# A change to a kernel

A Trainium2 kernel in raw Bass. Each change is traced through the code before it is run; then its result is given, and at the end why.

## The inputs

From the reference program:

~~~python
D_MODEL = 1024
BATCH = 1
SEQ = 512
DEPTH = 1
MEM_LEN = 256
HG_HEADS = 4
HG_KEY_DIM = 128
HG_VAL_DIM = 128
HG_KW = HG_HEADS * HG_KEY_DIM
HG_VW = HG_HEADS * HG_VAL_DIM
HG_CHUNK = 64
ATT_Q_HEADS = 8
ATT_KV_HEADS = 2
ATT_GROUP = ATT_Q_HEADS // ATT_KV_HEADS
ATT_HEAD_DIM = 64
ATT_QW = ATT_Q_HEADS * ATT_HEAD_DIM
ATT_KVW = ATT_KV_HEADS * ATT_HEAD_DIM
WINDOW = 128
ATT_BLOCK = 128
ROPE_THETA = 500000.0
ROT_DIM = ATT_HEAD_DIM // 4
MEM_HEADS = 4
MEM_HEAD_DIM = D_MODEL // MEM_HEADS
D_FF = 2816
CONV_WIDTH = 3
NORM_EPS = 1e-6
IN_SPLITS = (HG_KW, HG_KW, HG_KW, HG_VW, HG_VW, ATT_QW, ATT_KVW, ATT_KVW, D_MODEL, D_MODEL)
IN_COLS = sum(IN_SPLITS)
SPLIT_IDX = [int(c) for c in np.cumsum(IN_SPLITS)[:-1]]
DEPTH_2 = 2
N_EVEN = (DEPTH_2 + 1) // 2
N_ODD = DEPTH_2 // 2
POOL_WINDOWS = (2, 4, 8, 16)
POOL_GROUPS = len(POOL_WINDOWS)
POOL_DIM = D_MODEL // 2
POOL_GROUP_DIM = POOL_DIM // POOL_GROUPS
MLA_HEADS = 8
QK_NOPE_DIM = D_MODEL // 16
Q_BLOCK = 128
def setup_inputs(seed=0):
    out = dict(first_inputs(seed))
    for name, value in second_inputs(seed + 1).items():
        if name != "x":
            out[name + "_2"] = value
    return out
def setup_inputs(seed=0):
    import zlib
    import numpy as np
    out = dict(_drawn_inputs(seed))
    spreads = {}
    factors = {'norm_mix': 3.517,
     'hg_norm': 5.359,
     'attn_sink': 64.0,
     'norm_mem': 8.0,
     'norm_mem_kv': 8.0,
     'norm_ffn': 2.682,
     'conv_b': 7.71,
     'a_q_a_norm_2': 8.0,
     'a_kv_a_norm_2': 5.766,
     'a_q_head_norm_2': 8.0,
     'a_k_head_norm_2': 8.0,
     'ffn2_norm_2': 7.688,
     'a_pool_scale_2': 7.448}
    for name, (base, spread) in spreads.items():
        noise = np.random.default_rng([zlib.crc32(name.encode()), seed]).standard_normal(out[name].shape)
        drawn = base * np.exp(spread * noise) if base else spread * noise
        out[name] = __import__('jax').numpy.asarray(drawn.astype(out[name].dtype))
    for name, factor in factors.items():
        out[name] = (out[name] * factor).astype(out[name].dtype)
    return out
~~~

## The kernel

This version passes the check below. Parts that the changes do not touch are left out, as marked.

~~~python
from contextlib import ExitStack
import numpy as np
import concourse.bass as bass
from concourse import mybir
F32 = mybir.dt.float32
F32R = mybir.dt.float32r
U8 = mybir.dt.uint8
I32 = mybir.dt.int32
ALU = mybir.AluOpType
ACT = mybir.ActivationFunctionType
AX = mybir.AxisListType
P = 128
S = 512
D = 1024
KT = D // P
MEM = 256
FF = 2816
FT = FF // P
HEADS = 4
HK = 128
BLK = S // P
WIN_HEADS, WIN_KV, WIN_D = 8, 2, 64
WIN_TILES = WIN_HEADS // 2
MEM_HEADS, MEM_D = 4, 256
MLA_HEADS, MLA_NOPE, MLA_ROPE, MLA_V = 8, 64, 32, 64
MLA_QK = MLA_NOPE + MLA_ROPE
Q_LORA, KV_LORA, POOL = 384, 256, 512
# ... lines 28 to 31 left out
PHASES = [
# ... lines 33 to 36 left out
    ("a_in", 5, 10), ("mla", 3, 20), ("a_out", 4, 8),
# ... lines 38 to 42 left out
C0, T0 = {}, {}
_c = _t = 0
for _name, _n, _m in PHASES:
    C0[_name], T0[_name] = _c, _t
    _c, _t = _c + _n, _t + _m
CHUNKS = _c
RESIDUALS = ["mix_out", "mem_o", "down0", "down1", "a_out", "down2", "down3", "c_out", "down4"]
R0 = {name: KT * i for i, name in enumerate(RESIDUALS)}
N0 = {name: i for i, name in enumerate(RESIDUALS)}
COL = {}
_at = 0
for _name, _n in [("norm_mix", 8), ("norm_mem", 8), ("norm_mem_kv", 8), ("norm_ffn", 8), ("final_norm", 8),
                  ("ffn1_0", 8), ("ffn1_1", 8), ("mix_0", 8), ("mix_1", 8), ("ffn2_0", 8), ("ffn2_1", 8),
                  ("hg_norm", 4), ("conv_b", 22), ("conv_w0", 22), ("conv_w1", 22), ("conv_w2", 22),
                  ("q_a_norm", 3), ("kv_a_norm", 2), ("q_head", 1), ("k_head", 1), ("k_rope", 1), ("eps_qk", 1), ("pool_scale", 4),
                  ("cc_w0", 8), ("cc_w1", 8), ("cc_w2", 8), ("sink", 8), ("lb0", 8), ("lb1", 8),
                  ("inv_freq", 1), ("rot_sign", 1), ("eps", 1), ("eps_sq", 1), ("both", 8), ("root", 8)]:
    COL[_name] = _at
    _at += _n
# ... lines 62 to 68 stand in the diff
NCONST = _at
def row(tensor, i):
    if isinstance(i, int):
        return tensor[:, i, :]
# ... lines 73 to 77 left out
def free(ap, offset, dims):
    return bass.AP(tensor=ap.tensor, offset=ap.offset + offset, ap=[ap.ap[0]] + dims)
def build(nc, stream, x_in, mem_in, pos_in, par_in, const_in, out):
    ctx = ExitStack()
    with ctx:
# ... lines 83 to 88 left out
        def place(name, offset, shape, dt=F32):
            return nc.alloc_sbuf_tensor_at(name, shape, dt, offset=offset)
# ... lines 91 to 94 left out
        def hid(tile):
            return HID + TILE * tile
# ... lines 97 to 107 left out
        par = place("par", take(4 * NPAR), [P, NPAR])
        const2 = place("const2", take(4 * 2 * P), [P, 2 * P])
        ident, ones = const2[:, 0:P], const2[:, P:2 * P]
# ... lines 111 to 133 left out
        KC = [sq, ssum]
        A = [place(f"A{e}", hid(40) if e == 0 else TMP, [P, BLK, S]) for e in range(2)]
# ... lines 136 to 143 left out
        band, perm1 = wa_const[:, 0:384], wa_const[:, 384:512]
# ... lines 145 to 176 left out
        lat = place("lat", hid(5), [P, 6, S])
# ... lines 178 to 181 left out
        pl_hi = place("pl_hi", hid(21), [P, 4, S], F32R)
        pl_lo = place("pl_lo", hid(25), [P, 4, S], F32R)
        win = place("win", hid(36), [P, 7, PAD + S])
# ... lines 185 to 199 stand in the diff
        l_pT = [place(f"l_pT{e}", hid(14 + 3 * e), [P, 3, S]) for e in range(2)]
        o_t = [place(f"o_t{e}", hid(6 + e), [P, BLK, P]) for e in range(2)]
        cc_hi = place("cc_hi", hid(0), [P, KT, S], F32R)
# ... lines 203 to 207 left out
        ps = nc.alloc_psum_tensor("ps", [P, 8, S], F32)
# ... lines 209 to 213 left out
        acc_evac = sem("acc_evac")
# ... lines 215 to 247 left out
        rope2_landed, lat_sq, lat_stat, lat_std, lat_recip, lat_n, lat_hi_ready, lat_ready = (
            sem("rope2_landed"), sem("lat_sq"), sem("lat_stat"), sem("lat_std"), sem("lat_recip"), sem("lat_n"), sem("lat_hi_ready"), sem("lat_ready"))
        u_pad, pool_step, pl_hi_ready, pl_ready, mla_tile, cat0_hi, cat0_ready = (
            sem("u_pad"), sem("pool_step"), sem("pl_hi_ready"), sem("pl_ready"), sem("mla_tile"), sem("cat0_hi"), sem("cat0_ready"))
        mla_const, t5_ready, kr_sum, kr_copied = sem("mla_const"), sem("t5_ready"), sem("kr_sum"), sem("kr_copied")
        hd_sq, hd_stat, hd_std, hd_rstd = sem("hd_sq"), sem("hd_stat"), sem("hd_std"), sem("hd_rstd")
        rq_turned = sem("rq_turned")
        hd_rhi_ready, hd_rsplit, la_spread, la_norm = sem("hd_rhi_ready"), sem("hd_rsplit"), sem("la_spread"), sem("la_norm")
# ... lines 256 to 261 left out
        def pc(name, i, n=1):
            k = COL[name] + i
            return par[:, k:k + n] if isinstance(k, int) else par[:, bass.ds(k, n)]
        def cc(name, n):
            return const_in[:, CCOL[name]:CCOL[name] + n]
        UPS = {f"up{i}": i for i in range(5)}
        FOLLOWED = {
            "mix_out": "norm_mem", "mem_o": "norm_ffn", "down0": "both", "down1": "mix_0",
            "a_out": "ffn2_0", "down2": "ffn1_1", "down3": "mix_1", "c_out": "ffn2_1", "down4": None}
        SCALE = {"mix_out": 1.0, "mem_o": 1.0, "down0": 1.0, "down1": 0.5, "a_out": 1.0, "down2": 0.5, "down3": 0.5,
                 "c_out": 1.0, "down4": 0.5}
        XR0, _n = {}, 0
        for name in RESIDUALS:
            XR0[name] = KT + _n
            _n += KT if FOLLOWED[name] else 0
        STATS = ["mix_out", "mem_o", "down0", "renorm", "down1", "a_out", "down2", "down3", "c_out"]
        NS0 = {name: 1 + i for i, name in enumerate(STATS)}
        MLA_LAST = [7, 12, 19]
        def mla_done(engine, i):
            if i in MLA_LAST:
                engine.wait_ge(chunk_done, C0["mla"] + MLA_LAST.index(i) + 1)
# ... lines 283 to 288 stand in the diff
        TURNED_OF = {b: range(max(b - 1, 0), min(b + 2, BLK)) for b in range(BLK)}
        WINDOW_BANKS = [[2, 3, 4], [0, 1, 5]]
        WINDOW_AT = {1: (0, 0), 2: (1, 0), 0: (2, 0), 3: (2, 2 * P)}
# ... lines 292 to 314 left out
        def _(sp):
            def load(c, slot):
                src = stream[c] if isinstance(c, int) else stream[bass.ds(c, 1)].rearrange("a p n -> p (a n)")
                sp.dma_start(stage[slot][:, :], src).then_inc(landed[slot], 16)
# ... lines 319 to 336 left out
        def _(act):
            def split_hi(c):
# ... lines 339 to 345 left out
                act.activation(w_hi[slot][:, :], stage[slot][:, :], ACT.Copy).then_inc(hi_ready, 1)
            def stat(n, bias_scale=1.0 / D):
                act.wait_ge(stat_done, n + 1)
                act.activation(ssum[:, :], ps[:, 4, :], ACT.Sqrt, bias=pc("eps", 0), scale=bias_scale).then_inc(std_ready, 1)
            def residual(name):
                r0, t0, c0 = XR0[name], T0[name], C0[name]
                gain = FOLLOWED[name]
                per = 6 if name.startswith("down") else 2
                def step(it):
                    for pair in range(2):
                        for k in range(per // 2):
                            split_hi((c0 + 2 + pair * (per // 2) + k, it * per))
                        for e in range(2):
                            m = 2 * pair + e
                            if gain:
                                act.wait_ge(acc_evac, it * 4 + t0 + m + 1)
                                act.activation(row(x_hi, it * 4 + m), row(h, it * 4 + m), ACT.Copy,
                                               scale=pc(gain, it * 4 + m)).then_inc(x_hi_ready, 1)
                            if name == "down0":
                                act.wait_ge(both_ss, past(it * 4 + m))
                                act.activation(sq_b[:, e, :], row(h, it * 4 + m), ACT.Square,
                                               scale=pc("root", it * 4 + m)).then_inc(both_sq, 1)
# ... lines 368 to 372 left out
            def up(name):
                c0, t0, f0, conv = C0[name], T0[name], FT * UPS[name], name == "up0"
                def step(it):
                    split_hi((c0 + 2, it * 2))
                    for e in range(2):
# ... lines 378 to 380 left out
                        else:
                            act.wait_ge(acc_evac, it * 4 + t0 + e + 1)
                            act.activation(gate_b[:, e, 1:1 + S], gate_b[:, e, 1:1 + S], ACT.Silu).then_inc(silu_ready, 1)
                    split_hi((c0 + 3, it * 2))
                    for e in range(2):
                        act.wait_ge(prod_ready, it * 2 + f0 + e + 1)
                        act.activation(row(f_hi, it * 2 + e), up_b[:, e, :], ACT.Copy).then_inc(f_hi_ready, 1)
                walk(act, FT // 2, step)
            act.dma_start(par[:, :], par_in).then_inc(par_landed, 16)
            act.dma_start(const2[:, :], const_in[:, 0:2 * P]).then_inc(par_landed, 16)
            def first_piece(c, i):
                at = slice(i * S, (i + 1) * S)
                act.activation(w_hi[c][:, at], stage[c][:, at], ACT.Copy).then_inc(hi_ready if i == 3 else first_hi, 1)
# ... lines 394 to 482 left out
            def exponentials(v):
                j, p = v // 2, v % 2
                act.wait_ge(wa_max, 2 * v + 2)
                for n in range(BLK):
                    b, c = WINDOW_AT[n]
                    w = len(WINDOW_OF[n]) * P
                    act.activation(w_s[p][:, b, c:c + w], ps[:, WINDOW_BANKS[p][b], c:c + w], ACT.Exp,
                                   bias=small[:, 4 * p + n:4 * p + n + 1], accum_out=small[:, 8 + 4 * p + n:9 + 4 * p + n])
                act.activation(small[:, 16 + 4 * p:20 + 4 * p], small[:, 4 * p:4 * p + 4], ACT.Exp,
                               bias=pc("sink", j + 4 * p)).then_inc(wa_exp, 1)
            def turned(v):
                p = v % 2
                act.wait_ge(wa_turned, v + 1)
                act.activation(w_pT[p][:, 2, :], ps[:, WINDOW_BANKS[p][2], :], ACT.Copy).then_inc(wa_pT_act, 1)
            def out_hi(j):
                act.wait_ge(wa_back, j + 1)
                act.activation(att_hi[:, j, :], ps[:, 7, :], ACT.Copy).then_inc(wa_hi, 1)
# ... lines 500 to 503 left out
            act.activation(va[:, :, :], ps[:, 7, :].rearrange("p (a n) -> p a n", a=BLK), ACT.Copy).then_inc(va_ready, 1)
# ... lines 505 to 513 left out
            def mem_rounded(a, b):
                for k in range(a, b):
                    act.wait_ge(mem_n, k + 1)
                    act.activation(mem_hi[:, k, :], mem_t[:, k % 2, :], ACT.Copy).then_inc(mem_hi_ready, 1)
            c0 = C0["merge"]
            for j in range(4):
                split_hi((c0 + 2 + j, 0))
                for e in range(2):
                    act.wait_ge(mrg_sum, 2 * j + e + 1)
                    act.activation(mrg_hi[:, 2 * j + e, :], gates(j)[1][:, e, :], ACT.Copy).then_inc(mrg_hi_ready, 1)
# ... lines 524 to 527 left out
            act.activation(mem_r, ps[:, 5, 0:MEM], ACT.Sqrt, bias=pc("eps", 0), scale=1.0 / D).then_inc(mem_std, 1)
            mem_rounded(0, KT)
            residual("mix_out")
            def mem_chunks(name, to):
                c0, t0, n0 = C0[name], T0[name], 0 if name == "mem_k" else 4
                def step(it):
                    for j in range(2):
# ... lines 535 to 537 left out
                        act.activation(to(it * 2 + j), ps[:, b:b + 2, 0:MEM], ACT.Copy).then_inc(mem_kv, 1)
# ... lines 539 to 543 left out
            def q_rounded(u):
# ... lines 545 to 547 left out
                act.activation(qm_hi[u % 2][:, :, :], qm[:, :, :], ACT.Copy).then_inc(qm_hi_ready, 1)
            def exponentials(u):
                e = u % 2
                act.wait_ge(ma_max, u * 2 + 2)
                for n in range(BLK):
                    ins = act.activation(m_p[e][:, n, :], ps[:, 4 + n // 2, (n % 2) * MEM:(n % 2 + 1) * MEM], ACT.Exp,
                                         bias=small[:, 4 * e + n:4 * e + n + 1], scale=MEM_D ** -0.5,
                                         accum_out=small[:, 8 + 4 * e + n:9 + 4 * e + n])
                ins.then_inc(ma_exp, 1)
            def divided(u):
# ... lines 558 to 560 left out
                for n in range(BLK):
                    ins = act.activation(m_p[e][:, n, :], m_p[e][:, n, :], ACT.Copy, scale=small[:, 24 + 4 * e + n:25 + 4 * e + n])
# ... lines 563 to 568 left out
            for u in range(MEM_HEADS):
                more = u + 1 < MEM_HEADS
                act.wait_ge(ma_turned, u + 1)
                act.activation(pm_hi[:, :, :], ps[:, 6:8, :], ACT.Copy).then_inc(pm_hi_ready, 1)
# ... lines 573 to 577 left out
                act.activation(mo_hi[:, 2 * u:2 * u + 2, :], ps[:, 6:8, :], ACT.Copy).then_inc(ma_hi, 1)
# ... lines 579 to 586 left out
            act.wait_ge(stat_done, NS0["down0"] + 1)
            act.activation(both_sum, ps[:, 5, :], ACT.Sqrt, bias=pc("eps_sq", 0), scale=1.0 / D).then_inc(std_ready, 1)
            up("up1")
            stat(NS0["renorm"])
# ... lines 591 to 597 stand in the diff
            split_hi((c0 + 2, 0))
            split_hi((c0 + 3, 0))
            act.wait_ge(rope2_landed, 48)
# ... lines 601 to 615 stand in the diff
                               scale=1.0 / (Q_LORA if i == 0 else KV_LORA)).then_inc(lat_std, 1)
            split_hi((c0 + 5, 0))
            for n, i in enumerate((3, 4, 0, 1, 2)):
                act.wait_ge(lat_n, n + 1)
                act.activation(lat_hi[:, i, :], lat[:, i, :], ACT.Copy).then_inc(lat_hi_ready, 1)
# ... lines 621 to 652 stand in the diff
                act.wait_ge(la_max, 2 * v + 2)
                for n in range(BLK):
                    b, c = CAUSAL_AT[n + 1]
                    w = (n + 1) * P
                    ins = act.activation(l_p[e][:, b, c:c + w], ps[:, 3 * e + b, c:c + w], ACT.Exp, bias=small[:, 4 * e + n:4 * e + n + 1],
                                         scale=rq[:, 8 * n + v:8 * n + v + 1], accum_out=small[:, 8 + 4 * e + n:9 + 4 * e + n])
                ins.then_inc(la_exp, 1)
            def turned(v):
                e = v % 2
                act.wait_ge(la_turned, v + 1)
                act.activation(l_pT[e][:, 1, :], ps[:, 3 * e + 1, :], ACT.Copy).then_inc(la_pT_act, 1)
            def out_hi(pair):
                act.wait_ge(la_back, pair + 1)
                act.activation(cat_hi[1][:, pair, :], ps[:, 7, :], ACT.Copy).then_inc(la_hi, 1)
            exponentials(0)
            for v in range(MLA_HEADS):
                turned(v)
                if v + 1 < MLA_HEADS:
# ... lines 671 to 673 left out
                if 1 <= v < 5:
                    act.activation(cat_hi[0][:, v - 1, :], u_p[:, v - 1, PAD:PAD + S], ACT.Copy).then_inc(cat0_hi, 1)
# ... lines 676 to 687 left out
            def conv_mix(it):
                for j in range(2):
                    for k in range(3):
                        split_hi((c0 + 2 + 3 * j + k, it * 6))
                    for e in range(2):
                        act.wait_ge(cz_ready, it * 4 + 2 * j + e + 1)
                        act.activation(row(cc_hi, it * 4 + 2 * j + e), cv[:, e, :], ACT.Copy).then_inc(cc_hi_ready, 1)
# ... lines 695 to 700 left out
        def _(dve):
            for at_start in (rec_ready, mo_ready, mrg_ready, f_ready):
                dve.sem_inc(at_start, 1)
            def split_lo(c):
# ... lines 705 to 709 left out
                dve.tensor_tensor(w_lo[slot][:, :], stage[slot][:, :], w_hi[slot][:, :].bitcast(F32),
                                  ALU.subtract).then_inc(lo_ready, 1)
            def norm_rstd(n):
                dve.wait_ge(std_ready, n + 1)
                dve.reciprocal(rstd[:, :], ssum[:, :]).then_inc(rstd_ready, 1)
                dve.wait_ge(rstd_ready, n + 1)
            def residual(name):
                r0, t0, c0, n0 = XR0[name], T0[name], C0[name], N0[name]
                gain, scale = FOLLOWED[name], SCALE[name]
                per = 6 if name.startswith("down") else 2
                def step(it):
                    for pair in range(2):
# ... lines 722 to 726 left out
                        for e in range(2):
# ... lines 728 to 731 left out
                            dve.scalar_tensor_tensor(hm, ps[:, (t0 + m) % 4, :], scale, hm, ALU.mult, ALU.add).then_inc(acc_evac, 1)
                        split_lo((last + 2, it * per))
                        for e in range(2):
                            m = 2 * pair + e
                            if gain:
                                dve.wait_ge(x_hi_ready, it * 4 + (r0 + m + 1))
                                dve.scalar_tensor_tensor(row(x_lo, it * 4 + m), row(h, it * 4 + m), pc(gain, it * 4 + m),
                                                         row(x_hi, it * 4 + m).bitcast(F32), ALU.mult, ALU.subtract).then_inc(x_ready, 1)
# ... lines 740 to 744 left out
            def up(name):
                c0, t0, f0, conv = C0[name], T0[name], FT * UPS[name], name == "up0"
                def step(it):
                    dve.wait_ge(chunk_done, it * 2 + (c0 + 1))
                    for e in range(2):
                        dve.tensor_tensor(gate_b[:, e, 1:1 + S], ps[:, (t0 + e) % 4, :], rstd[:, :], ALU.mult).then_inc(acc_evac, 1)
# ... lines 751 to 804 left out
            c0, t0 = C0["qf"], T0["qf"]
# ... lines 806 to 993 left out
            t0 = T0["kv_a"]
# ... lines 995 to 1028 left out
            c0, t0 = C0["merge"], T0["merge"]
# ... lines 1030 to 1056 left out
            def mem_chunks(name, to, hi):
                c0, t0, n0 = C0[name], T0[name], 0 if name == "mem_k" else 4
# ... lines 1059 to 1088 left out
            def denominators(u):
                e = u % 2
                dve.wait_ge(ma_exp, u + 1)
                dve.reciprocal(small[:, 24 + 4 * e:28 + 4 * e], small[:, 8 + 4 * e:12 + 4 * e]).then_inc(ma_den, 1)
# ... lines 1093 to 1098 left out
            for u in range(MEM_HEADS):
# ... lines 1100 to 1103 left out
                dve.tensor_tensor(pm_lo[:, :, :], ps[:, 6:8, :], pm_hi[:, :, :].bitcast(F32), ALU.subtract).then_inc(ma_pT, 1)
# ... lines 1105 to 1109 left out
                for d in range(2):
                    dve.tensor_tensor(mo_lo[:, 2 * u + d, :], ps[:, 6 + d, :], mo_hi[:, 2 * u + d, :].bitcast(F32),
                                      ALU.subtract).then_inc(mo_ready, 1)
# ... lines 1113 to 1123 left out
            dve.reciprocal(rstd[:, :], both_sum).then_inc(rstd_ready, 1)
# ... lines 1125 to 1127 left out
            dve.reciprocal(sq[:, :], ssum[:, :]).then_inc(rstd_ready, 1)
            residual("down1")
            norm_rstd(NS0["down1"])
            c0, t0 = C0["a_in"], T0["a_in"]
            def a_in(j, split=True):
                dve.wait_ge(chunk_done, c0 + j + 1)
                for e in range(2):
                    i = 2 * j + e
                    target = lat[:, i, :] if i < 6 else u_p[:, i - 6, PAD:PAD + S]
                    dve.tensor_tensor(target, ps[:, (t0 + i) % 4, :], rstd[:, :], ALU.mult).then_inc(acc_evac, 1)
# ... lines 1138 to 1141 left out
            dve.wait_ge(rope2_landed, 48)
            dve.wait_ge(acc_evac, t0 + 6)
            dve.scalar_tensor_tensor(t5[:, :], lat[:, 5, :], pc("k_rope", 0), rope[:, :], ALU.mult, ALU.mult).then_inc(t5_ready, 1)
            a_in(3)
            def lat_normed(n, i):
                gain = pc("q_a_norm", i) if i < 3 else pc("kv_a_norm", i - 3)
                dve.scalar_tensor_tensor(lat[:, i, :], lat[:, i, :], gain, lat_r[:, 0 if i < 3 else 1, :], ALU.mult, ALU.mult).then_inc(lat_n, 1)
            def lat_rest(n, i):
                dve.wait_ge(lat_hi_ready, n + 1)
                dve.tensor_tensor(lat_lo[:, i, :], lat[:, i, :], lat_hi[:, i, :].bitcast(F32), ALU.subtract).then_inc(lat_ready, 1)
            dve.wait_ge(lat_std, 1)
            dve.reciprocal(lat_r[:, 1, :], lat_r[:, 1, :]).then_inc(lat_recip, 1)
# ... lines 1154 to 1157 left out
            dve.reciprocal(lat_r[:, 0, :], lat_r[:, 0, :]).then_inc(lat_recip, 1)
# ... lines 1159 to 1163 left out
            a_in(4, False)
            for i in range(3):
                lat_rest(2 + i, i)
            t0 = T0["mla"]
            def mla_evac(i):
                if i < 4:
                    dve.wait_ge(hd_sq, 2 + i)
                elif 8 <= i < 16:
                    dve.wait_ge(hd_sq, i - 2)
                else:
                    mla_done(dve, i)
                src = ps[:, (t0 + i) % 4, :]
                if i < 4:
                    ins = dve.tensor_copy(k_h[0:MLA_NOPE, 2 * i, :], src[0:MLA_NOPE])
                elif i < 8:
                    ins = dve.tensor_copy(v_mla[:, i - 4, :], src)
                elif i < 16:
                    ins = dve.scalar_tensor_tensor(q_h[:, i - 8, :], src, pc("q_head", 0), rope[:, :], ALU.mult, ALU.mult)
                else:
                    ins = dve.tensor_scalar(u_p[:, i - 16, PAD:PAD + S], src, pc("pool_scale", i - 16), None, ALU.mult)
                ins.then_inc(acc_evac, 1)
            def key_normed(v):
                dve.wait_ge(la_spread, v + 1)
                if v == 0:
                    dve.wait_ge(kr_copied, 1)
                dve.scalar_tensor_tensor(k_h[:, v, :], k_h[:, v, :], pc("k_head", 0), ps[:, 6 + v % 2, :], ALU.mult, ALU.mult).then_inc(la_norm, 1)
            for i in range(7):
                mla_evac(i)
# ... lines 1192 to 1204 stand in the diff
                for v in SPREAD_AT[i]:
                    key_normed(v)
                if i == 6:
                    for g in range(4):
                        dve.wait_ge(pl_hi_ready, g + 1)
                        dve.tensor_tensor(pl_lo[:, g, :], u_p[:, g, PAD:PAD + S], pl_hi[:, g, :].bitcast(F32), ALU.subtract).then_inc(pl_ready, 1)
# ... lines 1211 to 1217 stand in the diff
            def maxima(v):
                e = v % 2
                mx, nm, _, _ = cols(e)
                for bank, blocks in enumerate(SCORE_BANKS):
# ... lines 1222 to 1226 left out
                if v == 0:
                    dve.wait_ge(hd_rstd, 2)
                dve.wait_ge(la_max, 2 * v + 1)
                dve.scalar_tensor_tensor(nm, mx, -1.0, free(rq, v, [[MLA_HEADS, BLK]]), ALU.mult, ALU.mult).then_inc(la_max, 1)
            def denominators(v):
# ... lines 1232 to 1235 left out
                dve.reciprocal(rd, d4).then_inc(la_den, 1)
# ... lines 1237 to 1241 left out
            def out_divided(v):
# ... lines 1243 to 1246 left out
                dve.tensor_tensor(o_t[v // 2 % 2][:, :, half:half + MLA_V], ps[:, 6, :].rearrange("p (a n) -> p a n", a=BLK)[:, :, half:half + MLA_V],
                                  free(rd, 0, [[1, BLK], [0, MLA_V]]), ALU.mult).then_inc(la_ot, 1)
            def out_lo(pair):
                dve.wait_ge(la_hi, pair + 1)
                dve.tensor_tensor(cat_lo[1][:, pair, :], ps[:, 7, :], cat_hi[1][:, pair, :].bitcast(F32), ALU.subtract).then_inc(cat1_ready, 1)
            maxima(0)
            maxima(1)
            for v in range(MLA_HEADS):
                denominators(v)
                turned(v)
                if 2 <= v < 6:
                    dve.wait_ge(cat0_hi, v - 1)
                    dve.tensor_tensor(cat_lo[0][:, v - 2, :], u_p[:, v - 2, PAD:PAD + S], cat_hi[0][:, v - 2, :].bitcast(F32), ALU.subtract).then_inc(cat0_ready, 1)
# ... lines 1260 to 1281 left out
            def conv_taps(it, j):
                for e in range(2):
# ... lines 1284 to 1286 left out
                    dve.tensor_scalar(y, u[:, 2:2 + S], pc("cc_w2", f), None, ALU.mult).then_inc(cv_step, 1)
                    dve.wait_ge(cv_step, it * 12 + (6 * j + 3 * e + 1))
                    dve.scalar_tensor_tensor(y, u[:, 1:1 + S], pc("cc_w1", f), y, ALU.mult, ALU.add).then_inc(cv_step, 1)
                    dve.wait_ge(cv_step, it * 12 + (6 * j + 3 * e + 2))
                    dve.scalar_tensor_tensor(y, u[:, 0:S], pc("cc_w0", f), y, ALU.mult, ALU.add).then_inc(cv_step, 1)
            def conv_mix(it):
                for j in range(2):
# ... lines 1294 to 1301 left out
                    for e in range(2):
                        f = it * 4 + 2 * j + e
                        dve.wait_ge(cc_hi_ready, it * 4 + 2 * j + e + 1)
                        dve.tensor_tensor(row(cc_lo, f), cv[:, e, :], row(cc_hi, f).bitcast(F32), ALU.subtract).then_inc(cc_ready, 1)
# ... lines 1306 to 1311 left out
        def _(pool):
            def sums(name):
# ... lines 1314 to 1321 left out
                def own(m):
# ... lines 1323 to 1338 left out
            def up(name):
                t0, f0 = T0[name], FT * UPS[name]
                def step(it):
                    for e in range(2):
                        pool.wait_ge(silu_ready, it * 2 + (f0 + e + 1))
                        pool.wait_ge(acc_evac, it * 4 + (t0 + 2 + e + 1))
# ... lines 1345 to 1350 left out
            def ls_copies(it):
# ... lines 1352 to 1354 left out
                for level in range(1, 9):
                    for e in range(2):
                        w, nb, base, pitch, _ = ls_level(it, level, e)
                        q4 = free(QQ[e][:, :, :], 0, [[2 * w, nb], [S + w, 2], [1, w]])
                        tq = free(base, 1, [[2, nb], [pitch - 1, 2], [0, w]])
# ... lines 1360 to 1371 left out
            acc, square = ssum[:, 0:MEM], sq[:, 0:MEM]
            pool.wait_ge(mem_landed, 16)
            pool.tensor_tensor(acc, mem_raw[:, 0, :], mem_raw[:, 0, :], ALU.mult).then_inc(mem_sq_ready, 1)
            for k in range(1, KT):
                pool.wait_ge(mem_sq_ready, 2 * k - 1)
                pool.tensor_tensor(square, mem_raw[:, k, :], mem_raw[:, k, :], ALU.mult).then_inc(mem_sq_ready, 1)
                pool.wait_ge(mem_sq_ready, 2 * k)
                pool.tensor_tensor(acc, acc, square, ALU.add).then_inc(mem_sq_ready, 1)
# ... lines 1380 to 1385 left out
            for m in range(KT):
                pool.tensor_scalar(h[:, m, :], h[:, m, :], pc("final_norm", m), None, ALU.mult).then_inc(renormed, 1)
# ... lines 1388 to 1391 left out
            pool.wait_ge(renormed, 2 * KT)
            sums("down1")
            pool.wait_ge(chunk_done, C0["a_in"])
# ... lines 1395 to 1403 stand in the diff
                    return u_p[:, g, cut]
                n = slice(g.start, g.stop) if i % 2 else slice(g.start + 3, g.stop + 3)
                return win[:, n, cut]
# ... lines 1407 to 1411 left out
            pool.wait_ge(rope2_landed, 48)
# ... lines 1413 to 1416 left out
            for g in range(4):
# ... lines 1418 to 1420 left out
                pool.tensor_tensor(u, b, u, ALU.subtract).then_inc(pool_step, 1)
# ... lines 1422 to 1441 left out
        def _(pe):
# ... lines 1443 to 1473 left out
            def stat(n):
                pe.wait_ge(ss_ready, 9 * n)
                pe.matmul(ps[:, 4, :], ones, ssum[:, :], start=True, stop=True).then_inc(stat_done, 1)
            def both():
                pe.wait_ge(both_ss, KT + 2)
                pe.matmul(ps[:, 5, :], ones, both_sum, start=True, stop=True).then_inc(stat_done, 1)
            def linear(name, x, ready=None, n=None, before=None, width=S):
                c0, t0 = C0[name], T0[name]
# ... lines 1482 to 1493 left out
            def down(name):
                c0, t0, f0 = C0[name], T0[name], FT * UPS["up" + name[4:]]
# ... lines 1496 to 1543 left out
            def ls_heads(it):
# ... lines 1545 to 1548 left out
                for level in range(LEVELS):
                    w = 1 << (level - 1) if level else 0
                    for e in range(2):
# ... lines 1552 to 1563 left out
                        if level < 8:
                            for b in range(BLK):
                                if level == 0:
                                    lhs, rhs = A[e][:, 3, b * P:(b + 1) * P], A[e][:, 2, b * P:(b + 1) * P]
                                else:
                                    dims = [[2 * w, P // (2 * w)], [S + w, 2], [1, w]]
                                    lhs, rhs = KC[e][:, b * P:(b + 1) * P], free(qq, b * P, dims)
# ... lines 1571 to 1718 left out
            for i in range(2, len(BRANCHES)):
                branch(i)
                if i == 2:
                    pe.wait_ge(mem_sq_ready, 2 * KT - 1)
                    pe.matmul(ps[:, 5, 0:MEM], ones, ssum[:, 0:MEM], start=True, stop=True).then_inc(mem_stat, 1)
# ... lines 1724 to 1796 left out
            c, t = C0["a_in"], T0["a_in"]
# ... lines 1798 to 1804 left out
            for n, i in enumerate((3, 4, 0, 1, 2)):
                pe.wait_ge(lat_sq, 5 if n == 1 else max(i + 1, 4))
                mm = pe.matmul(ps[:, 5 if i < 3 else 6, :], ones, lat_q2[:, i, :], start=(i in (0, 3)), stop=(i in (2, 4)))
                if i in (2, 4):
                    mm.then_inc(lat_stat, 1)
            x_tiles(3, 4, KT)
            x_tiles(4, 0, 4)
            pe.wait_ge(rope2_landed, 48)
# ... lines 1813 to 1825 stand in the diff
                chunk = c + sum(i > m for m in MLA_LAST)
                begin(chunk, t + i, 1)
                bank = (t + i) % 4
                if i < 4:
                    if i == 0:
                        pe.wait_ge(lat_ready, 2)
# ... lines 1832 to 1834 left out
                elif i < 8:
# ... lines 1836 to 1839 left out
                elif i < 16:
                    if i == 8:
                        pe.wait_ge(lat_ready, 5)
# ... lines 1843 to 1847 left out
                    mm = products(ps[:, bank, :], w_at(chunk, 9 * P + (i - 16) * P, P), (pl_hi[:, i - 16, :], pl_lo[:, i - 16, :]), True, True)
                mm.then_inc(chunk_done if i in MLA_LAST else mla_tile, 1)
            def spread(v):
# ... lines 1851 to 1859 stand in the diff
            for i in range(2):
# ... lines 1861 to 1881 stand in the diff
                if v >= 2:
                    pe.wait_ge(la_pT, v - 1)
                    pe.wait_ge(la_pT_act, v - 1)
                else:
                    pe.wait_ge(acc_evac, T0["a_out"] - 1 + e)
                for blocks in SCORE_BANKS:
                    for n in blocks:
# ... lines 1889 to 1891 left out
                        mm = pe.matmul(ps[:, 3 * e + b, at_col + n * P:at_col + w], ident_r[:, :], causal_r[:, :], start=False, stop=True)
                    mm.then_inc(la_scores, 1)
            def turn(v):
                e = v % 2
                pe.wait_ge(la_exp, v + 1)
                for kb in range(BLK):
                    to, to_col = CAUSAL_AT[BLK - kb]
                    for n in range(kb, BLK):
                        b, at_col = CAUSAL_AT[n + 1]
                        mm = pe.transpose(ps[:, 3 * e + to, to_col + (n - kb) * P:to_col + (n - kb + 1) * P],
                                          l_p[e][:, b, at_col + kb * P:at_col + (kb + 1) * P], ident)
# ... lines 1903 to 1916 left out
            def back(pair):
# ... lines 1918 to 1920 left out
                for n in range(BLK):
                    mm = pe.transpose(ps[:, 7, n * P:(n + 1) * P], o_t[pair % 2][:, n, :], ident)
# ... lines 1923 to 2028 left out
def _params(a):
    par = np.zeros((P, NPAR), np.float32)
    def put(name, cols):
        par[:cols.shape[0], COL[name]:COL[name] + cols.shape[1]] = cols
# ... lines 2033 to 2045 left out
    put("k_head", np.concatenate([a["a_k_head_norm_2"][0][:MLA_NOPE], np.ones(P - MLA_NOPE, np.float32)])[:, None])
    put("k_rope", a["a_k_head_norm_2"][0][_ROTARY][:, None])
    put("eps_qk", np.full((P, 1), MLA_QK * EPS, np.float32))
# ... lines 2049 to 2058 left out
    put("eps", np.full((P, 1), EPS, np.float32))
    put("eps_sq", np.full((P, 1), EPS * EPS, np.float32))
    return par
def _constants():
    c = np.zeros((P, NCONST), np.float32)
    i, j = np.arange(P)[:, None], np.arange(P)[None, :]
    def put(name, a):
        c[:a.shape[0], CCOL[name]:CCOL[name] + a.shape[1]] = a
    put("ident", np.eye(P))
    put("ones", np.ones((P, P)))
    band = np.zeros((P, BLK, 384))
    key = np.arange(384)[None, :] - P
    for n in range(BLK):
        ok = (np.abs(i - key) <= P) & (key + n * P >= 0) & (key + n * P < S)
        band[:, n] = np.where(ok, 0.0, NEG)
    put("band", band[:, 1])
    half = WIN_D // 8
    d = np.arange(P) % WIN_D
    partner = np.where(d < half, np.arange(P) + half, np.where(d < 2 * half, np.arange(P) - half, -1))
# ... lines 2078 to 2088 stand in the diff
    cos, sin = np.cos(ang).T, np.sin(ang).T
    put("rope", np.concatenate([np.ones((MLA_NOPE, S)), cos, cos, -sin, sin]))
    count = np.stack([1.0 / np.minimum(np.arange(1, S + 1), 2 << g) for g in range(4)])
    put("levels", _level_masks().reshape(P, -1))
# ... lines 2093 to 2117 left out
~~~

## The check

Each version is built for the chip and then run in the instruction-level simulator with its race detector on. The run must end, and the outputs must be finite and agree with the reference within bounds. A version can fail by a data race, a semaphore race, a deadlock, NaN or inf, wrong values, a read of memory that it has not written, or a refusal by the build. The simulator fills memory that was never written with NaN and refuses most reads of bytes that still belong to an earlier tile.

## Change 1, to the kernel above

~~~diff
--- before.py
+++ after.py
@@ -62,7 +62,7 @@
 NPAR = _at
 CCOL = {}
 _at = 0
-for _name, _n in [("ident", P), ("ones", P), ("band", 384), ("perm1", P), ("causal", P), ("twice", P), ("sel", 48),
+for _name, _n in [("ident", P), ("ones", P), ("band", 384), ("perm1", P), ("causal", P), ("twice", P), ("sel", 224),
                   ("rope", S), ("count", 4 * S), ("levels", 7 * P)]:
     CCOL[_name] = _at
     _at += _n
@@ -185,15 +185,15 @@
         cnt = place("cnt", TMP, [P, 4, S])
         v_mla = place("v_mla", hid(29), [P, BLK, MLA_HEADS * MLA_V])
         t5 = place("t5", hid(31), [P, S])
-        pc2 = place("pc2", hid(33), [P, 2 * P + 48])
-        causal, twice, sel = pc2[:, 0:P], pc2[:, P:2 * P], pc2[:, 2 * P:2 * P + 48]
+        pc2 = place("pc2", hid(33), [P, 2 * P + 224])
+        causal, twice, sel = pc2[:, 0:P], pc2[:, P:2 * P], pc2[:, 2 * P:2 * P + 224]
         rope = place("rope", ROPE, [P, S])
         ident_r, causal_r = place("ident_r", ROPE + TILE, [P, P], F32R), place("causal_r", ROPE + TILE + 4 * P, [P, P], F32R)
         cat_hi = [place("cat_hi0", hid(36), [P, 4, S], F32R), place("cat_hi1", hid(20), [P, 4, S], F32R)]
         cat_lo = [place("cat_lo0", hid(40), [P, 4, S], F32R), place("cat_lo1", hid(25), [P, 4, S], F32R)]
         q_h = place("q_h", XH_AT, [P, MLA_HEADS, S])
         k_h = place("k_h", XL_AT, [P, MLA_HEADS, S])
-        hd_q = [place(f"hd_q{e}", hid(34 + e), [P, S]) for e in range(2)]
+        hd_q = [place(f"hd_q{e}", hid(tile), [P, S]) for e, tile in enumerate((34, 35, 8, 9))]
         hd_r, rq = sq, rstd[:, 0:4 * MLA_HEADS]
         hd_rhi, hd_rlo = place("hd_rhi", hid(5), [P, S], F32R), place("hd_rlo", hid(6), [P, S], F32R)
         l_p = [place(f"l_p{e}", hid(8 + 3 * e), [P, 3, S]) for e in range(2)]
@@ -283,6 +283,7 @@
             else:
                 engine.wait_ge(mla_tile, i + 1 - sum(m < i for m in MLA_LAST))
         SCORE_BANKS = [[3], [2, 0], [1]]
+        KEY_SQUARE = [0, 2, 3, 1]
         SPREAD_AT = {2: [0, 1], 3: [2, 3], 4: [4], 5: [5], 6: [6], 7: [7]}
         CAUSAL_AT = {4: (0, 0), 3: (1, 0), 1: (1, 3 * P), 2: (2, 0)}
         TURNED_AT = {0: (2, 0), 1: (0, 0), 2: (1, 0), 3: (2, 2 * P)}
@@ -591,7 +592,7 @@
             residual("down1")
             act.wait_ge(chunk_done, C0["a_in"])
             act.dma_start(rope[:, :], cc("rope", S)).then_inc(rope2_landed, 16)
-            act.dma_start(pc2[:, :], const_in[:, CCOL["causal"]:CCOL["causal"] + 2 * P + 48]).then_inc(rope2_landed, 16)
+            act.dma_start(pc2[:, :], const_in[:, CCOL["causal"]:CCOL["causal"] + 2 * P + 224]).then_inc(rope2_landed, 16)
             act.dma_start(cnt[:, :, :], cc("count", 4 * S).rearrange("p (a n) -> p a n", a=4)).then_inc(rope2_landed, 16)
             stat(NS0["down1"])
             c0, t0 = C0["a_in"], T0["mla"]
@@ -601,15 +602,15 @@
             act.activation(ident_r[:, :], ident, ACT.Copy).then_inc(mla_const, 1)
             act.activation(causal_r[:, :], causal, ACT.Copy).then_inc(mla_const, 1)
             split_hi((c0 + 4, 0))
-            def square(n, src):
-                if n >= 2:
-                    act.wait_ge(hd_stat, n - 1)
-                act.activation(hd_q[n % 2][:, :], src, ACT.Square).then_inc(hd_sq, 1)
+            def head_square(i):
+                mla_done(act, 8 + i)
+                act.wait_ge(hd_stat, 2 + i // 4)
+                act.activation(hd_q[i % 4][:, :], ps[:, (t0 + 8 + i) % 4, :], ACT.Square).then_inc(hd_sq, 1)
             for i in (0, 1, 2, 3, 4):
                 act.wait_ge(acc_evac, T0["a_in"] + i + 1)
                 act.activation(lat_q2[:, i, :], lat[:, i, :], ACT.Square).then_inc(lat_sq, 1)
             act.wait_ge(acc_evac, T0["a_in"] + 6)
-            square(0, lat[:, 5, :])
+            act.activation(hd_q[1][:, :], lat[:, 5, :], ACT.Square).then_inc(hd_sq, 1)
             for i in (1, 0):
                 act.wait_ge(lat_stat, 2 - i)
                 act.activation(lat_r[:, i, :], ps[:, 5 + i, :], ACT.Sqrt, bias=pc("eps", 0),
@@ -621,32 +622,29 @@
             for i in range(4):
                 mla_done(act, i)
                 src = ps[:, (t0 + i) % 4, :]
-                if i:
-                    act.wait_ge(hd_stat, i)
-                act.activation(hd_q[(1 + i) % 2][:, :], src, ACT.Square)
+                if i == 3:
+                    act.wait_ge(hd_stat, 1)
+                act.activation(hd_q[KEY_SQUARE[i]][:, :], src, ACT.Square)
                 act.activation(k_h[0:MLA_NOPE, 2 * i + 1, :], src[MLA_NOPE:2 * MLA_NOPE], ACT.Copy).then_inc(hd_sq, 1)
                 if i == 1:
                     split_hi((c0 + 6, 0))
             act.wait_ge(kr_sum, 1)
             act.activation(k_h[MLA_NOPE:P, :, :], free(ps[MLA_NOPE:P, 5, :], 0, [[0, MLA_HEADS], [1, S]]), ACT.Copy).then_inc(kr_copied, 1)
-            act.wait_ge(hd_stat, 5)
-            act.activation(hd_r[0:8, :], ps[0:8, 4, :], ACT.Sqrt, bias=par[0:8, COL["eps"]:COL["eps"] + 1], scale=1.0 / MLA_QK).then_inc(hd_std, 1)
+            act.wait_ge(hd_stat, 2)
+            act.activation(hd_r[:, :], ps[:, 4, :], ACT.Sqrt, bias=pc("eps", 0), scale=1.0 / MLA_QK).then_inc(hd_std, 1)
             split_hi((c0 + 7, 0))
-            mla_done(act, 8)
-            square(5, ps[:, (t0 + 8) % 4, :])
+            head_square(0)
             act.wait_ge(hd_rstd, 1)
-            act.wait_ge(u_pad, 3)
-            act.activation(hd_rhi[0:8, :], hd_r[0:8, :], ACT.Copy).then_inc(hd_rhi_ready, 1)
+            act.activation(hd_rhi[:, :], hd_r[:, :], ACT.Copy).then_inc(hd_rhi_ready, 1)
             for i in range(1, 8):
-                mla_done(act, 8 + i)
-                square(5 + i, ps[:, (t0 + 8 + i) % 4, :])
+                head_square(i)
                 if i == 6:
                     for g in range(4):
                         act.wait_ge(pool_step, 8 + g + 1)
                         act.activation(pl_hi[:, g, :], u_p[:, g, PAD:PAD + S], ACT.Copy).then_inc(pl_hi_ready, 1)
-            act.wait_ge(hd_stat, 13)
+            act.wait_ge(hd_stat, 4)
             act.wait_ge(hd_rsplit, 1)
-            act.activation(hd_r[0:8, :], ps[0:8, 5, :], ACT.Sqrt, bias=par[0:8, COL["eps_qk"]:COL["eps_qk"] + 1]).then_inc(hd_std, 1)
+            act.activation(hd_r[:, :], ps[:, 5, :], ACT.Sqrt, bias=pc("eps_qk", 0)).then_inc(hd_std, 1)
             split_hi((c0 + 8, 0))
             def exponentials(v):
                 e = v % 2
@@ -1192,13 +1190,13 @@
                 if i == 1:
                     split_lo((c0 + 6, 0))
             dve.wait_ge(hd_std, 1)
-            dve.reciprocal(hd_r[0:8, :], hd_r[0:8, :]).then_inc(hd_rstd, 1)
+            dve.reciprocal(hd_r[:, :], hd_r[:, :]).then_inc(hd_rstd, 1)
             mla_evac(7)
             split_lo((C0["mla"] + 2, 0))
             mla_evac(8)
             dve.wait_ge(hd_rstd, 1)
             dve.wait_ge(hd_rhi_ready, 1)
-            dve.tensor_tensor(hd_rlo[0:8, :], hd_r[0:8, :], hd_rhi[0:8, :].bitcast(F32), ALU.subtract).then_inc(hd_rsplit, 1)
+            dve.tensor_tensor(hd_rlo[:, :], hd_r[:, :], hd_rhi[:, :].bitcast(F32), ALU.subtract).then_inc(hd_rsplit, 1)
             mla_evac(9)
             for i in range(2, 8):
                 mla_evac(8 + i)
@@ -1211,7 +1209,7 @@
             for i in range(16, 20):
                 mla_evac(i)
             dve.wait_ge(rq_turned, 1)
-            dve.reciprocal(rq, ps[:, 6, 0:4 * MLA_HEADS]).then_inc(hd_rstd, 1)
+            dve.reciprocal(rq.rearrange("p (n m g) -> p n m g", n=BLK, m=2), free(ps[:, 6, :], 0, [[P, BLK], [1, 2], [32, 4]])).then_inc(hd_rstd, 1)
             def cols(e):
                 return (small[:, 56 + 4 * e:60 + 4 * e], small[:, 4 * e:4 * e + 4], small[:, 8 + 4 * e:12 + 4 * e],
                         small[:, 24 + 4 * e:28 + 4 * e])
@@ -1395,9 +1393,7 @@
             pool.memset(u_p[:, :, 0:PAD], 0.0)
             pool.memset(win[:, :, 0:PAD], 0.0).then_inc(u_pad, 1)
             pool.wait_ge(u_pad, 1)
-            pool.wait_ge(lat_ready, 5)
-            pool.memset(hd_rhi[:, :].bitcast(F32), 0.0).then_inc(u_pad, 1)
-            pool.memset(hd_rlo[:, :].bitcast(F32), 0.0).then_inc(u_pad, 1)
+            pool.wait_ge(acc_evac, T0["a_in"] + 10)
             def window(i, g, shift=0):
                 cut = slice(PAD - shift, PAD + S - shift)
                 if i == 0:
@@ -1813,13 +1809,20 @@
             pe.wait_ge(t5_ready, 1)
             pe.wait_ge(lat_std, 2)
             pe.matmul(ps[:, 5, :], twice, t5[:, :], start=True, stop=True).then_inc(kr_sum, 1)
-            def square_sum(n):
-                pe.wait_ge(hd_sq, n + 1)
-                if n == 5:
+            pe.wait_ge(hd_sq, 1)
+            pe.matmul(ps[:, 4, :], sel[:, 0:P], hd_q[1][:, :], start=True, stop=False).then_inc(hd_stat, 1)
+            def key_sums():
+                pe.wait_ge(hd_sq, 5)
+                for g in range(4):
+                    mm = pe.matmul(ps[32 * g:32 * g + 32, 4, :], sel[:, P:P + 32], hd_q[KEY_SQUARE[g]][:, :], start=False, stop=True)
+                mm.then_inc(hd_stat, 1)
+            def query_sums(m):
+                pe.wait_ge(hd_sq, 9 + 4 * m)
+                if m == 0:
                     pe.wait_ge(kr_copied, 1)
-                lhs = sel[:, 16:24] if n == 0 else sel[:, 8 - 2 * n:16 - 2 * n] if n < 5 else sel[:, 45 - n:53 - n]
-                pe.matmul(ps[0:8, 4 if n < 5 else 5, :], lhs, hd_q[n % 2][:, :], start=(n in (0, 5)), stop=(n in (4, 12))).then_inc(hd_stat, 1)
-            square_sum(0)
+                for g in range(4):
+                    mm = pe.matmul(ps[32 * g:32 * g + 32, 5, :], sel[:, P + 32 + 32 * m:P + 64 + 32 * m], hd_q[g][:, :], start=(m == 0), stop=(m == 1))
+                mm.then_inc(hd_stat, 1)
             x_tiles(4, 4, KT)
             c, t = C0["mla"], T0["mla"]
             def mla_out(i):
@@ -1851,9 +1854,9 @@
                 if v == 0:
                     pe.wait_ge(hd_rsplit, 1)
                     pe.wait_ge(mla_const, 2)
-                else:
-                    pe.wait_ge(la_norm, max(v - 1, 1))
-                own = free(ident_r[:, :], v, [[0, P]])
+                elif v > 1:
+                    pe.wait_ge(la_norm, v - 1)
+                own = free(ident_r[:, :], 32 * (v // 2) + v % 2, [[0, P]])
                 out_ap = ps[:, 6 + v % 2, :]
                 pe.matmul(out_ap, own, hd_rhi[:, :], start=True, stop=False)
                 pe.matmul(out_ap, own, hd_rlo[:, :], start=False, stop=True).then_inc(la_spread, 1)
@@ -1861,21 +1864,23 @@
                 mla_out(i)
             for i in range(2, 6):
                 mla_out(i)
-                square_sum(i - 1)
+            key_sums()
             for i in range(6, 9):
                 mla_out(i)
             for i in range(1, 8):
                 mla_out(8 + i)
-                square_sum(4 + i)
+                if i == 5:
+                    query_sums(0)
                 for v in SPREAD_AT.get(i, []):
                     spread(v)
-            square_sum(12)
             for i in range(16, 20):
                 mla_out(i)
+                if i == 17:
+                    query_sums(1)
             pe.wait_ge(la_norm, MLA_HEADS)
             pe.wait_ge(hd_std, 2)
             for n in range(BLK):
-                mm = pe.transpose(ps[:, 6, 8 * n:8 * n + 8], hd_r[0:8, n * P:(n + 1) * P], ident[0:8, 0:8])
+                mm = pe.transpose(ps[:, 6, n * P:(n + 1) * P], hd_r[:, n * P:(n + 1) * P], ident)
             mm.then_inc(rq_turned, 1)
             def scores(v):
                 e = v % 2
@@ -2078,11 +2083,13 @@
     put("perm1", (i == partner[None, :]).astype(np.float32))
     put("causal", np.where(j <= i, 0.0, NEG))
     put("twice", ((i >= MLA_NOPE) & (j >= MLA_NOPE) & (i % MLA_ROPE == j % MLA_ROPE)).astype(np.float32))
-    sel = np.zeros((P, 48))
-    sel[:MLA_NOPE, 6] = 1.0
-    sel[MLA_NOPE:, 7] = 1.0
-    sel[MLA_NOPE:MLA_QK, 16:24] = 1.0
-    sel[:MLA_QK, 40] = 1.0
+    sel = np.zeros((P, 224))
+    for g in range(4):
+        sel[MLA_NOPE:MLA_QK, 32 * g:32 * g + 2] = 1.0
+    sel[:MLA_NOPE, P] = 1.0
+    sel[MLA_NOPE:, P + 1] = 1.0
+    sel[:MLA_QK, P + 32] = 1.0
+    sel[:MLA_QK, P + 65] = 1.0
     put("sel", sel)
     freq = np.float32(10000.0) ** (-np.arange(0, MLA_ROPE, 2, dtype=np.float32) / np.float32(MLA_ROPE))
     ang = np.arange(S, dtype=np.float32)[:, None] * freq[None, :]
~~~

### Trace

1. The hunks, in order.
   - `sel` grows from 48 to 224 columns in the constants.
   - `pc2`, its slices and its DMA follow.
   - `hd_q` becomes four buffers, at hid tiles 34, 35, 8, 9.
   - `KEY_SQUARE` is new.
   - ACT: squares use four buffers, `hd_stat` targets shrink to 1..4, and the roots and `hd_rhi` cover 128 partitions. The `u_pad` 3 wait goes.
   - DVE: reciprocal and `hd_rlo` cover 128 partitions; `rq` is gathered with a strided read of bank 6.
   - Pool: two memsets and the `lat_ready` 5 wait go; an `acc_evac` wait comes.
   - PE: sums go to four 32-partition groups of banks 4 and 5, `spread` changes its index and wait, and the transposes become 128x128.
   - `_constants` builds the new `sel`.

2. Space and constants. `pc2` has 2*128+224 = 480 floats, 1920 bytes. A [P, S] fp32 tile is 2048 bytes, so tile 33 does not reach `hd_q0` at 34. `causal`, `twice`, `sel` are adjacent in the CCOL list, so one DMA of 480 columns carries all three. The highest slice, `P + 64 + 32m` at m=1, ends at 224.

3. Do tiles 8 and 9 still hold live data? `lat` starts at tile 5, so they are `lat[:, 3]` and `lat[:, 4]`. ACT writes `hd_q[2]` at key i=1 after `mla_done(act, 1)`, i.e. `mla_tile` 2. PE issues tile 0 only after `lat_ready` 2, which DVE gives after `lat_rest` of 3 and 4. That follows their last normalising, squaring and rounding. `hd_q[3]` at i=2 is later still. At the far end, `l_p0` occupies tiles 8 to 10. ACT writes it after `hd_stat` 4, after the last PE read. Both ends are ordered. The placements of `lat_q2`, `lat_hi`, `lat_lo` and `u_p` are left out.

4. Key squares. The rope square goes to `hd_q[1]` and makes `hd_sq` 1. Keys go to 0, 2, 3, 1, making 2, 3, 4, 5; only i=3 reuses a buffer, and it waits `hd_stat` 1, given by the matmul that read it. `key_sums` waits 5 and gives `hd_stat` 2 on its last matmul. The Trainium skill's TensorE page says matmuls complete in program order, so one increment covers four.

5. Does bank 4 accumulate correctly across different output widths? The opening matmul uses `sel[:, 0:P]`, start=True, and writes all 128 partitions, with the rope sum in rows 32g and 32g+1. It sets the bits in all four quadrants. Each later matmul adds in its own quadrant with start=False. Column P selects rows 0..63 (head 2g), column P+1 rows 64..127 (head 2g+1). Key head v lies at row 32*(v//2)+v%2. The page on PSUM gives bits per quadrant and column, and start partitions 0/32/64/96 are the legal column tiles. ACT read the old bank 4 in `stat` before `hd_sq` 1.

6. Query squares. `head_square(i)` makes `hd_sq` 6+i. For i=0..3 the wait is `hd_stat` 2, so the key squares have been consumed; i=4..7 waits 3, from `query_sums(0)`. `query_sums(0)` waits 9 = 5+4 and `query_sums(1)` waits 13 = 5+8. Head 4m+g is in `hd_q[g]`. At m=0 column P+32 is local column 0, at m=1 column P+65 is local column 1, so head 4m+g lands at row 32g+m. Bank 5's group opens per quadrant with start=True at m=0 after `kr_copied`, so the earlier reader is done.

7. Can the four-deep buffering form a cycle? DVE's evac of tile 12 waits `hd_sq` 10, so `head_square(4)`, so `hd_stat` 3, so PE past `mla_out(13)`. Bank reuse for 13 needs evac 9, which waits only `hd_sq` 7. Before that PE runs `spread(4)`, which waits `la_norm` 3; DVE issues key_normed 0..3 at i=2 and 3, before evac 12. `mla_out(14)` and `(15)` need evacs 10 and 11. `spread(6)` needs `la_norm` 5, given after evac 12; `spread(7)` needs 6, after evac 13 at `hd_sq` 11. `query_sums(1)` after tile 17 needs `head_square(7)`, which needs tile 15 and the pool steps at ACT's i=6, and no later tile. PE, ACT and DVE all advance. The body of `begin` is left out, so bank reuse at distance four is read from the `% 4`.

8. Were the memsets needed? `hd_rhi` and `hd_rlo` were partly written before; now both are written over 128 partitions. Rows with no head hold sqrt(0+eps), whose reciprocal is finite, so zero selector weights give zero, not NaN. Their tiles 5 and 6 were `lat[:, 0]` and `lat[:, 1]`. ACT writes `hd_rhi` after `head_square(0)` has waited for tile 8, and PE issues tile 8 after `lat_ready` 5. DVE writes `hd_rlo` after `hd_rhi_ready`. The lost waits are replaced by that chain.

9. Pool. `acc_evac` at T0["a_in"]+10 means tiles 0..9 are evacuated, including all four `u_p` groups 6..9, so the windows read finished data. The former `lat_ready` 5 came after them. The win pads are memset and waited on with `u_pad` 1. Printed lines show no other wait for `u_pad` above 1.

10. `spread(1)` loses its `la_norm` 1 wait. It writes bank 7, while `key_normed(0)` reads bank 6, so different banks. No printed reader of bank 7 is pending after the memory attention. `spread(2)` rewrites bank 6 after `la_norm` 1, and `spread(3)` bank 7 after 2. The index 32*(v//2)+v%2 gives 0, 1, 32, 33, ..., 97, matching step 5.

11. Root and transposes. ACT rewrites `hd_r` after `hd_stat` 4 and `hd_rsplit` 1, so DVE's read of the old values is finished. PE waits `la_norm` 8 and `hd_std` 2, then four [128,128] fp32 transposes fill columns 0..511 of bank 6, exactly 2 KiB. DVE reads n*128 + m + 32g into 8n + 4m + g, i.e. head 4m+g at block n, the layout that `free(rq, v, [[8, 4]])` expects. The input has three free dims, one PSUM source. The following scores for e=1 touch banks 3, 4, 5; ACT's read of 5 precedes `hd_std` 2.

12. Weighing. No fault was found. The riskiest new access is `hd_q[2]`/`hd_q[3]` over `lat`, closed by `pe.wait_ge(lat_ready, 2)` on one side and `act.wait_ge(hd_stat, 4)` on the other. What remains is unprinted placement and the builder's acceptance of the 32-column groups. The forecast is a pass.

Verdict before the run: it passes the check (chance of passing: 85 in 100).

### Result

The version passed the check. It also gave the right result on a Trainium2 chip.

## Why change 1 passed

A near version read memory that it had not written, or went out of bounds:

~~~text
RuntimeError: Attempt to read data for sbuf tensor u_p_133 (id: 90) accessed memory that's potentially conflicting with
  - f_hi_69 (line 90, 
~~~

From that version to this one:

~~~diff
--- before.py
+++ after.py
@@ -1394,4 +1394,5 @@
             pool.memset(win[:, :, 0:PAD], 0.0).then_inc(u_pad, 1)
             pool.wait_ge(u_pad, 1)
+            pool.wait_ge(acc_evac, T0["a_in"] + 10)
             def window(i, g, shift=0):
                 cut = slice(PAD - shift, PAD + S - shift)
~~~

The likeliest break is Pool's first read of `u_p`. The change removes `pool.wait_ge(lat_ready, 5)`, and that wait also covered the `u_p` evacuations: DVE gives the fifth `lat_ready` only after `a_in(4, False)`.

The new line `pool.wait_ge(acc_evac, T0["a_in"] + 10)` restores that order. `("a_in", 5, 10)` has ten tiles. `target` sends tiles 0 to 5 to `lat` and 6 to 9 to `u_p[:, i - 6, PAD:PAD + S]`, each with one increment, so the target of ten covers all four groups.

The near version lacks only this line. Its last printed wait before `window`, `pool.wait_ge(u_pad, 1)`, proves that the pads were zeroed and says nothing of the data columns. The message names a read of `u_p` on bytes still belonging to `f_hi`, which fits Pool reading before DVE had written. That the reader is Pool's window arithmetic is likely; the message is cut and names no engine.

The rule comes from the check, which refuses most reads of an earlier tile's bytes, and from the Trainium skill's overview, by which engines synchronize only through semaphores. This version passed in the simulator and was right on the chip; the near version on the chip is not run.

The trace in hindsight. The forecast was right. Step 9 decided it: ten evacuations include the four `u_p` groups, and the old `lat_ready` wait came after them. Step 12 ranked `hd_q[2]` and `hd_q[3]` over `lat` as the riskiest access, while the near run broke at the `u_p` wait that step 9 had closed. Step 3 left unseen placements open, step 7 read bank reuse from `% 4` with `begin` left out, and step 10 relied on printed readers of bank 7 only. The result settles the doubt over the 32-column groups: they were built and gave right values on the chip. The pass found no fault in the unseen placements.

To carry over. When a change deletes a memset together with the wait before it, list every later read on that engine that the wait also protected, and check that a remaining or new wait covers the writes to those bytes.
